# A change to a kernel

A Trainium2 kernel in Tile for eight cores. Each change is traced through the code before it is run; then its result is given, and at the end why.

## The inputs

From the reference program:

~~~python
D_MODEL = 2048
BATCH = 1
SEQ = 256
DEPTH = 1
D_MIX = D_MODEL
A_WIDTH = D_MIX // 2
A_HEADS = 8
A_HEAD_DIM = A_WIDTH // A_HEADS
IDX_HEADS = 16
IDX_DIM = 64
TOPK_MAX = 256
Q_BLOCK = 64
B_WIDTH = D_MIX - A_WIDTH
B_HEADS = 4
B_KEY_WIDTH = B_WIDTH // 2
B_DK = B_KEY_WIDTH // B_HEADS
B_DV = B_WIDTH // B_HEADS
GATE_RANK = 16
GATE_TEMP = 16.0
CHUNK = 64
NUM_BUCKETS = 32
MAX_DISTANCE = 128
EPS = 1e-6
IN_WIDTHS = (A_WIDTH, A_WIDTH, A_WIDTH, A_WIDTH,
             IDX_HEADS * IDX_DIM, IDX_DIM, IDX_HEADS,
             B_KEY_WIDTH, B_KEY_WIDTH, B_WIDTH, B_WIDTH,
             GATE_RANK)
IN_COLS = sum(IN_WIDTHS)
kernel_name = "hymba_dsa_gla_adaln_trunk"
_drawn_inputs = setup_float32
def setup_float32(seed: int = 0) -> dict:
    key = jax.random.key(0)
    ks = jax.random.split(key, 12)
    f32 = jnp.float32
    nrm = lambda k, shape, s: jax.random.normal(k, shape, f32) * s
    return {
        "x": nrm(ks[0], (BATCH, SEQ, D_MODEL), 1.0),
        "c": nrm(ks[1], (BATCH, D_MODEL), 1.0),
        "w_ada": nrm(ks[2], (DEPTH, D_MODEL, 3 * D_MODEL), 0.5 * D_MODEL ** -0.5),
        "b_ada": nrm(ks[3], (DEPTH, 3 * D_MODEL), 0.02),
        "norm_g": 1.0 + nrm(ks[4], (DEPTH, D_MODEL), 0.02),
        "w_in": nrm(ks[5], (DEPTH, D_MODEL, IN_COLS), D_MODEL ** -0.5),
        "w_alpha_up": nrm(ks[6], (DEPTH, GATE_RANK, B_KEY_WIDTH), GATE_RANK ** -0.5),
        "b_alpha": nrm(ks[7], (DEPTH, B_KEY_WIDTH), 0.02),
        "gla_g": 1.0 + nrm(ks[8], (DEPTH, B_DV), 0.02),
        "w_out": nrm(ks[9], (DEPTH, D_MIX, D_MODEL), D_MIX ** -0.5),
        "rel_bias": nrm(ks[10], (NUM_BUCKETS, A_HEADS), 0.5),
        "final_g": 1.0 + nrm(ks[11], (D_MODEL,), 0.02),
    }
def setup_float32(seed=0):
    import zlib
    import numpy as np
    out = dict(_drawn_inputs(seed))
    spreads = {}
    factors = {'b_ada': 3.811,
     'norm_g': 7.565,
     'b_alpha': 30.617,
     'gla_g': 33.376,
     'rel_bias': 3.618,
     'final_g': 8.644}
    for name, (base, spread) in spreads.items():
        noise = np.random.default_rng([zlib.crc32(name.encode()), seed]).standard_normal(out[name].shape)
        drawn = base * np.exp(spread * noise) if base else spread * noise
        out[name] = __import__('jax').numpy.asarray(drawn.astype(out[name].dtype))
    for name, factor in factors.items():
        out[name] = (out[name] * factor).astype(out[name].dtype)
    return out
def setup_inputs():
    return {k: jnp.asarray(v).astype(jnp.bfloat16) for k, v in setup_float32(0).items()}
~~~

## The kernel

This version passes the check below.

~~~python
import math
import numpy as np
from concourse import bass, mybir
from concourse import libnrt as L
BF = mybir.dt.bfloat16
F32 = mybir.dt.float32
SYNC = mybir.DependencyInfo(mybir.DependencyClass.Sync, mybir.DependencyReason.DATA)
ACT = mybir.ActivationFunctionType
OP = mybir.AluOpType
AX = mybir.AxisListType
GROUPS = [list(range(8))]
EIGHT = ("core_a", "core_b", "hbm")
NEG = -(2.0 ** 100)
TAKEN = -(2.0 ** 127)
CLAMP = 16.0 * 80.0
def input_shard_spec():
    return {
        "x": (None, None, EIGHT),
        "norm_g": (None, EIGHT),
        "w_alpha_up": (None, None, ("core_a", "core_b")),
        "b_alpha": (None, ("core_a", "core_b")),
        "gla_g": (None, "hbm"),
        "w_out": (None, None, EIGHT),
        "rel_bias": (None, EIGHT),
        "final_g": (EIGHT,),
    }
def bucket_bounds():
    d = np.arange(256)
    df = np.maximum(d, 1).astype(np.float32)
    large = 16 + (np.log(df / np.float32(16)) / np.float32(math.log(8.0)) * np.float32(16)).astype(np.int32)
    large = np.minimum(large, 31)
    return np.where(d < 16, d, large)
def onehot_table():
    b = bucket_bounds()
    t = np.zeros((33, 384), np.float32)
    for j in range(383):
        d = 255 - j
        if d >= 0:
            t[b[d], j] = 1.0
        else:
            t[32, j] = 1.0
    return t
def selection_table():
    t = np.zeros((128, 32), np.float32)
    for p in range(128):
        t[p, p % 32] = 1.0
    return t
def head_table():
    t = np.zeros((16, 16), np.float32)
    for c in range(4):
        for e in range(2):
            for g in range(2):
                t[4 * (2 * g + c // 2) + 2 * (c % 2) + e, 4 * c + 2 * g + e] = 1.0
    return t
def causal_table():
    t = np.where(np.arange(256)[None, :] <= np.arange(256)[:, None], 0.0, NEG).astype(np.float32)
    return t.reshape(2, 8, 16, 256).transpose(1, 0, 2, 3).reshape(256, 256).astype(mybir.dt.np(BF))
def decay_table():
    tri = np.zeros((128, 128), np.float32)
    for c in (0, 64):
        tri[c:c + 64, c:c + 64] = -np.triu(np.ones((64, 64)))
    mid, last = tri[:, [31, 95]], tri[:, [63, 127]]
    return np.concatenate([tri - np.repeat(mid, 64, axis=1), last - mid, last, mid], axis=1)
def packed_table():
    t = np.zeros((8, 128, 184), np.float32)
    t[:, :, 0:32] = selection_table()
    t[:, :, 32:166] = decay_table()
    t[:, 0:16, 166:182] = head_table()
    t[0::2, :, 182] = 128.0 ** -0.5
    t[1::2, :, 182] = 1.0
    for r in range(8):
        t[r, 2 * (r // 2):2 * (r // 2) + 2, 183] = 1.0 / 256.0
    return t.reshape(1024, 184)
def peer(arm, r):
    phys = L.logical_to_physical_core_id(arm.logical - arm.logical % 8 + r, arm.node_id_4)
    pa = L.PhysicalAddress.from_phys(phys, node_id=arm.node_id_4)
    return dict(pid=pa.pnc, routing_id=pa.rid, dma_engine_mask=L.get_dma_mask_from_physical(arm.pa.phys, phys))
def arrivals(arm, r):
    phys = L.logical_to_physical_core_id(arm.logical - arm.logical % 8 + r, arm.node_id_4)
    return L.get_dma_mask_from_physical(phys, arm.pa.phys).bit_count()
def kernel(tc, ins, outs):
    nc = tc.nc
    with (
        tc.sbuf_pool(name="sb", bufs=1) as sb,
        tc.tile_pool(name="ps", bufs=8, space=bass.MemoryType.PSUM) as ps,
        tc.tile_pool(name="dr", bufs=1, space=bass.MemoryType.DRAM) as dr,
    ):
        body(tc, nc, ins, outs[0], sb, ps, dr)
def body(tc, nc, ins, out, sb, ps, dr):
    pid = nc.sync.partition_id()
    pid_ve = nc.vector.partition_id()
    par = pid % 2
    pair = pid // 2
    PE, DVE, ACTE, POOL, SP = (nc.tensor, nc.vector, nc.scalar, nc.gpsimd, nc.sync)
    onehot_d = nc.inline_tensor(onehot_table().astype(mybir.dt.np(BF)), name="onehot_tab")
    pack_d = nc.inline_tensor(packed_table(), name="pack_tab")
    causal_d = nc.inline_tensor(causal_table(), name="causal_tab")
    def bank(name):
        return ps.tile([128, 512], F32, name=name, tag="b")
    def bank16(name):
        return ps.tile([128, 1024], BF, name=name, tag="b")
    def tile(name, shape, dt=F32):
        return sb.tile(shape, dt, name=name)
    modc = tile("modc", [128, 4])
    hown = tile("hown", [128, 2, 256], BF)
    hT = [tile(f"hT{b}", [128, 8, 256], BF) for b in range(2)]
    ssx = tile("ssx", [128, 2])
    ssxall = tile("ssxall", [128, 8, 2])
    zst = tile("zst", [128, 8, 2, 2, 16])
    zq8 = tile("zq8", [128, 8, 64])
    ikst = tile("ikst", [128, 32])
    bast = tile("bast", [32, 32], BF)
    ikall = tile("ikall", [128, 8, 2, 16])
    baall = tile("baall", [32, 8, 2, 16], BF)
    zbst = tile("zbst", [128, 2, 256], BF)
    zrx = tile("zrx", [128, 2, 256], BF)
    wsl = tile("wsl", [128, 2, 96], BF)
    sp = tile("sp", [96, 8, 32])
    spall = tile("spall", [96, 8, 32])
    qk = tile("qk", [128, 2, 256], BF)
    vst = tile("vst", [128, 2, 256], BF)
    vv = tile("vv", [128, 2, 2, 128], BF)
    xst = tile("xst", [128, 2, 256], BF)
    qk = tile("qk", [128, 2, 256], BF)
    gg = tile("gg", [128, 2, 256])
    msk = tile("msk", [32, 256], BF)
    mall = tile("mall", [128, 2, 256], BF)
    ssrow = tile("ssrow", [1, 256], BF)
    ssall = tile("ssall", [8, 256], BF)
    mixb = tile("mixb", [128, 256], BF)
    mixball = [tile(f"mixball{t}", [128, 8, 128], BF) for t in range(2)]
    mixa = tile("mixa", [128, 2, 128], BF)
    mixaall = [tile(f"mixaall{t}", [128, 8, 128], BF) for t in range(2)]
    zall = [tile(f"zall{t}", [128, 8, 256], BF) for t in range(2)]
    zssall = [tile(f"zssall{t}", [128, 8, 2]) for t in range(2)]
    shared = [t[:] for t in (ssxall, *hT, spall, zq8, ikall, baall, zrx, qk, vv, mall, ssall, *mixball, *mixaall, *zall, *zssall)]
    E = mybir.EngineType
    with (
        tc.manual_schedule(engines={E.PE, E.DVE, E.Activation, E.Pool, E.SP}),
        tc.collective(replica_groups=GROUPS, shared_outs=shared, sems=21) as cc,
    ):
        (S_XS, S_H0, S_H1, S_WS, S_Z, S_ZB, S_X, S_V, S_M, S_SS, S_MB0, S_MB1, S_MA0, S_MA1, S_O0, S_O1, S_Q0, S_Q1, S_IK, S_BA, LOC) = cc.sems
        sent = {r: 0 for r in range(8)}
        LINC = POOL.remote_dma_broadcast_local_sem_inc
        def bcast(dst, src, sem, **pat):
            for r in range(8):
                sent[r] += LINC
            return cc.remote_dma_broadcast_einops(dst, src, remote_sem=sem, local_sem=LOC, **pat)
        def exchange(sem, bufs, sends, wait=True):
            for arm in tc.SwitchCoreId([E.Pool], n=128):
                me = arm.logical % 8
                n = 0
                for r, dst, src in sends(me):
                    to = peer(arm, r)
                    cc.remote_dma(dst, src, remote_sem=sem, local_sem=LOC, **to)
                    n += to["dma_engine_mask"].bit_count()
                if arm.logical < 8:
                    sent[me] += n
                if wait:
                    arrived(arm, sem, bufs, sends)
        def arrived(arm, sem, bufs, sends):
            me = arm.logical % 8
            total = sum(arrivals(arm, s) for s in range(8) for r, _, _ in sends(s) if r == me)
            if total:
                cc.wait_inc(sem, total, acquire=bufs)
        def await_all(sem, bufs, sends):
            for arm in tc.SwitchCoreId([E.Pool], n=128):
                arrived(arm, sem, bufs, sends)
        flow = []
        def paced(inst, depth=5):
            if len(flow) >= depth:
                tc.add_manual_dep(inst.ins, flow[-depth], SYNC, reason="bounded number of loads in flight")
            flow.append(inst.ins.name)
        x_sb = tile("x_sb", [128, 2, 256], BF)
        crow = tile("crow", [16, 128], BF)
        brow = tile("brow", [1, 3, 256], BF)
        gcol = tile("gcol", [128, 2], BF)
        onehot = tile("onehot", [33, 384], BF)
        relb = tile("relb", [32, 1], BF)
        ACTE.dma_start(out=crow[:], in_=ins["c"][0].rearrange("(k p) -> k p", p=128))
        ACTE.dma_start(out=x_sb[:], in_=ins["x"][0].rearrange("(t p) d -> p t d", p=128))
        ACTE.preload_act_table_set("natural_log_exp_and_others")
        w_ada = ins["w_ada"][0].rearrange("(k p) c -> p k c", p=128)
        w_in = ins["w_in"][0].rearrange("(k p) c -> p k c", p=128)
        w_in_b = ins["w_in"][0].rearrange("(r b p) c -> p b r c", b=2, p=128)
        wss = tile("wss", [128, 16, 2, 256], BF)
        for kk in range(0, 16, 4):
            for j in range(2):
                paced(SP.dma_start(out=wss[:, kk:kk + 4, j, :],
                                   in_=w_ada[:, kk:kk + 4, bass.ds(pid * 256 + 2048 * j, 256)]), 5)
            if kk == 0:
                SP.dma_start(out=brow[:], in_=ins["b_ada"].rearrange("o (j c) -> o j c", j=3)[:, :, bass.ds(pid * 256, 256)])
            if kk == 4:
                SP.dma_start(out=gcol[:], in_=ins["norm_g"][0].rearrange("(k p) -> p k", p=128))
        SP.dma_start(out=wsl[:, :, 0:80], in_=w_in[:, bass.ds(pid * 2, 2), 5120:5200])
        SP.dma_start(out=wsl[:, :, 80:96], in_=w_in[:, bass.ds(pid * 2, 2), 8272:8288])
        ones = tile("ones", [128, 128], BF)
        DVE.memset(ones[:], 1.0)
        ones32 = tile("ones32", [128, 128])
        DVE.memset(ones32[:], 1.0)
        eps = tile("eps", [128, 1])
        DVE.memset(eps[:], 1e-6)
        qbias = tile("qbias", [128, 1])
        DVE.memset(qbias[:], -0.5 * math.log(128.0))
        ident = tile("ident", [128, 128], BF)
        POOL.affine_select(out=ident[:], in_=ones[:], pattern=[[-1, 128]], compare_op=OP.is_equal, fill=0.0,
                           base=0, channel_multiplier=1)
        relw = tile("relw", [33, 128], BF)
        POOL.memset(relw[:], NEG)
        walpha = tile("walpha", [33, 128], BF)
        POOL.memset(walpha[0:32], 0.0)
        ident32 = tile("ident32", [128, 128])
        DVE.tensor_copy(out=ident32[:], in_=ident[:])
        sq = tile("sq", [128, 2, 256], BF)
        for t in range(2):
            ACTE.activation(sq[:, t, :], x_sb[:, t, :], ACT.Square, accum_out=ssx[:, t:t + 1])
        cc.wait_inc(S_XS, bcast(ssxall[:], ssx[:], S_XS, repeat="R p f -> S p R f"), acquire=[ssxall[:]])
        for t in range(2):
            POOL.memset(zall[t][:], 0.0)
        wz, wx, wv, wy, wg, wo = (tile(n, [128, 16, 256], BF) for n in ("wz", "wx", "wv", "wy", "wg", "wo"))
        def load(dst, off, ks=(0, 4, 8, 12)):
            for k in ks:
                paced(SP.dma_start(out=dst[:, k:k + 4, :], in_=w_in_b[:, k // 8, k % 8:k % 8 + 4, bass.ds(off, 256)]))
        wz_off = pair * 256 + par * 1104 + 4096
        load(wz, wz_off, (0, 4, 8))
        csig = tile("csig", [16, 128])
        ACTE.activation(csig[:], crow[:], ACT.Exp, scale=-1.0)
        DVE.tensor_scalar(csig[:], csig[:], 1.0, None, OP.add)
        DVE.reciprocal(csig[:], csig[:])
        cact_r = tile("cact_r", [16, 128], BF)
        DVE.tensor_tensor(cact_r[:], csig[:], crow[:], OP.mult)
        pxt = bank16("pxt")
        for t in range(2):
            for b in range(2):
                PE.transpose(pxt[:, 256 * b + 128 * t:256 * b + 128 * (t + 1)], x_sb[:, t, 128 * b:128 * (b + 1)], ident[:])
        pcg = bank16("pcg")
        PE.transpose(pcg[:, 0:16], cact_r[:], ident[0:16, 0:16])
        cT = tile("cT", [128, 16], BF)
        DVE.tensor_copy(out=cT[:], in_=pcg[:, 0:16])
        pmod = bank("pmod")
        warm = bank("warm")
        def mod_cols(ks):
            for k in ks:
                for j in range(2):
                    for h in range(2):
                        c = 2 * j + h
                        PE.matmul(pmod[:, c:c + 1], lhsT=wss[:, k, j, 128 * h:128 * (h + 1)], rhs=cT[:, k:k + 1],
                                  start=(k == 0 and c == 0), stop=(k == 15 and c == 3))
                if k == 3:
                    for j in range(2):
                        for h in range(2):
                            PE.matmul(pmod[:, 2 * j + h:2 * j + h + 1], lhsT=brow[0:1, j, 128 * h:128 * (h + 1)],
                                      rhs=ones[0:1, 0:1], start=False, stop=False)
        def awake(n):
            for w in range(n):
                PE.matmul(warm[:], lhsT=wss[:, w, 0, 0:128], rhs=wss[:, w].rearrange("p a b -> p (a b)"), start=True, stop=True)
        mod_cols(range(0, 8))
        rsx = tile("rsx", [128, 2])
        rdg = tile("rdg", [128, 2, 128])
        rbc = tile("rbc", [128, 256])
        uT = tile("uT", [128, 2, 256])
        DVE.tensor_reduce(rsx[:], ssxall[:].rearrange("p r t -> p t r"), AX.X, OP.add)
        ACTE.activation(rsx[:], rsx[:], ACT.Ln, scale=1.0 / 2048, bias=eps[:, 0:1])
        ACTE.activation(rsx[:], rsx[:], ACT.Exp, scale=-0.5)
        for t in range(2):
            DVE.tensor_scalar(rdg[:, t, :], ident32[:], rsx[:, t:t + 1], None, OP.mult)
        prb = bank("prb")
        PE.matmul(prb[:, 0:256], lhsT=ones32[:], rhs=rdg[:].rearrange("p a b -> p (a b)"), start=True, stop=True)
        DVE.tensor_copy(out=rbc[:], in_=prb[:, 0:256])
        DVE.tensor_tensor(uT[:], pxt[:, 0:512].rearrange("p (b c) -> p b c", b=2),
                          rbc[:].unsqueeze(1).to_broadcast([128, 2, 256]), OP.mult)
        mod_cols(range(8, 12))
        awake(2)
        mod_cols(range(12, 16))
        DVE.scalar_tensor_tensor(out=modc[:, 0:2], in0=pmod[:, 2:4], scalar=1.0, in1=gcol[:], op0=OP.add, op1=OP.mult)
        DVE.tensor_copy(out=modc[:, 2:4], in_=pmod[:, 0:2])
        gates = {}
        def after(inst, gate):
            tc.add_manual_dep(inst.ins, gates[gate].ins.name, SYNC, reason="leave the queues to the exchange")
        DVE.tensor_scalar(hown[:, 0, :], uT[:, 0, :], modc[:, 0:1], modc[:, 2:3], OP.mult, OP.add)
        gates["h"] = ACTE.activation(hown[:, 1, :], uT[:, 1, :], ACT.Identity, bias=modc[:, 3:4], scale=modc[:, 1:2])
        for b in range(2):
            sem = (S_H0, S_H1)[b]
            cc.wait_inc(sem, bcast(hT[b][:], hown[:, b, :], sem, repeat="R p f -> S p R f"), acquire=[hT[b][:]])
        ACTE.dma_start(out=relb[:], in_=ins["rel_bias"][:, :])
        pack = tile("pack", [128, 184])
        causal = tile("causal", [32, 256], BF)
        glag = tile("glag", [128, 1], BF)
        fgb = tile("fgb", [128, 256], BF)
        ACTE.dma_start(out=onehot[:], in_=onehot_d[:, :])
        ACTE.dma_start(out=walpha[32:33, :], in_=ins["b_alpha"][:, :])
        ACTE.dma_start(out=glag[:], in_=ins["gla_g"].rearrange("o p -> p o"))
        ACTE.dma_start(out=walpha[16:32, :], in_=ins["w_alpha_up"][0])
        def by_rank(a):
            return a.rearrange("p (t r q) -> p r t q", t=2, r=8)
        awake(6)
        psm = bank("psm")
        for b in range(2):
            PE.matmul(psm[0:96, 0:256], lhsT=wsl[:, b, :], rhs=hown[:, b, :], start=(b == 0), stop=(b == 1))
        gates["s"] = DVE.tensor_copy(out=sp[:].rearrange("p r (t q) -> p r t q", t=2), in_=by_rank(psm[0:96, 0:256]))
        awake(1)
        cc.wait_inc(S_WS, bcast(spall[:], sp[:].rearrange("p r f -> p (r f)"), S_WS, rearrange="R p (S f) -> S p R f"), acquire=[spall[:]])
        POOL.tensor_copy(out=relw[0:32, :], in_=relb[:].to_broadcast([32, 128]))
        smc = tile("smc", [96, 32])
        DVE.tensor_reduce(smc[:], spall[:].rearrange("p r f -> p f r"), AX.X, OP.add)
        iwq = tile("iwq", [16, 32])
        for e in range(2):
            DVE.tensor_copy(out=ikst[64 * e:64 * (e + 1), :], in_=smc[0:64, :])
        DVE.tensor_copy(out=bast[:], in_=smc[64:96, :])
        gates["b"] = DVE.tensor_copy(out=iwq[:], in_=smc[64:80, :])
        cc.wait_inc(S_IK, bcast(ikall[:].rearrange("p r t q -> p r (t q)"), ikst[:], S_IK, repeat="R p f -> S p R f"), acquire=[ikall[:]])
        cc.wait_inc(S_BA, bcast(baall[:].rearrange("p r t q -> p r (t q)"), bast[:], S_BA, repeat="R p f -> S p R f"), acquire=[baall[:]])
        sel, ntri, hsel, xscale = pack[:, 0:32], pack[:, 32:166], pack[0:16, 166:182], pack[:, 182:183]
        brep = tile("brep", [128, 384], BF)
        bd = dr.tile([128, 384], BF, name="bd")
        wv_off = pair * 256 + par * 4176 + 2048
        held = SP.dma_start(out=wz[:, 12:16, :], in_=w_in_b[:, 1, 4:8, bass.ds(wz_off, 256)])
        after(held, "h")
        paced(held)
        held = SP.dma_start(out=wv[:, 0:4, :], in_=w_in_b[:, 0, 0:4, bass.ds(wv_off, 256)])
        after(held, "s")
        paced(held)
        load(wv, wv_off, (4,))
        SP.dma_start(out=pack[:], in_=pack_d[bass.ds(pid * 128, 128), :])
        SP.dma_start(out=causal[:], in_=causal_d[bass.ds(pid * 32, 32), :])
        held = SP.dma_start(out=wv[:, 8:12, :], in_=w_in_b[:, 1, 0:4, bass.ds(wv_off, 256)])
        after(held, "b")
        paced(held)
        def hk(k):
            return hT[k // 8][:, k % 8, :]
        def columns(ps_of, w, js, ks):
            for k in ks:
                for j in js:
                    p, first, last = ps_of(j)
                    PE.matmul(p, lhsT=w[:, k, 128 * j:128 * (j + 1)], rhs=hk(k),
                              start=(k == 0 and first), stop=(k == 15 and last))
        pz = [bank("pz0"), bank("pz1")]
        z_of = lambda j: (pz[j][:, 0:256], True, True)
        columns(z_of, wz, (0, 1), range(0, 12))
        pb = bank("pb")
        PE.matmul(pb[:, 0:384], lhsT=relw[:], rhs=onehot[:], start=True, stop=True)
        columns(z_of, wz, (0, 1), range(12, 16))
        ACTE.copy(out=zst[:, :, 0], in_=by_rank(pz[0][:, 0:256]))
        gates["z"] = DVE.tensor_copy(out=zst[:, :, 1], in_=by_rank(pz[1][:, 0:256]))
        ACTE.copy(out=zbst[:, 0], in_=pz[0][:, 0:256])
        DVE.tensor_copy(out=zbst[:, 1], in_=pz[1][:, 0:256])
        ACTE.copy(out=brep[:], in_=pb[:, 0:384])
        baT = tile("baT", [33, 2, 8, 16], BF)
        POOL.memset(baT[32:33], 1.0)
        ACTE.copy(out=baT[0:32], in_=baall[:].rearrange("p r t q -> p t r q"))
        def zb_sends(me):
            p, i = me // 2, me % 2
            return [(2 * (2 * (p % 2) + j) + e, zrx[:, p // 2], zbst[:, j])
                    for j in range(2) for e in range(2)] if i == 1 else []
        cc.wait_inc(S_Z, bcast(zq8[:], zst[:].rearrange("p r j t q -> p (r j t q)"), S_Z, rearrange="R p (S f) -> S p R f"),
                    acquire=[zq8[:]])
        exchange(S_ZB, [zrx[:]], zb_sends)
        held = SP.dma_start(out=wv[:, 12:16, :], in_=w_in_b[:, 1, 4:8, bass.ds(wv_off, 256)])
        after(held, "z")
        paced(held)
        load(wx, pair * 256 + par * 1024)
        pv = bank("pv")
        def v_proj(ks):
            for k in ks:
                for t in range(2):
                    PE.matmul(pv[:, 256 * t:256 * (t + 1)], lhsT=hk(k)[:, 128 * t:128 * (t + 1)], rhs=wv[:, k, :],
                              start=(k == 0 and t == 0), stop=(k == 15 and t == 1))
        v_proj(range(0, 5))
        v_proj(range(5, 8))
        piw = bank("piw")
        for c in range(4):
            PE.matmul(piw[32 * c:32 * (c + 1), 0:4], lhsT=iwq[:], rhs=hsel[:, 4 * c:4 * (c + 1)],
                      start=True, stop=True)
        ppre = bank("ppre")
        for t in range(2):
            s = slice(128 * t, 128 * (t + 1))
            PE.matmul(ppre[:, s], lhsT=baT[:, t].rearrange("p r q -> p (r q)"), rhs=walpha[:], start=(t == 0), stop=(t == 1))
        meanw = tile("meanw", [8, 128], BF)
        zq = tile("zq", [128, 4, 64])
        DVE.tensor_copy(out=zq[:], in_=zq8[:].rearrange("p (a b) f -> p a b f", b=2)[:, :, 0, :])
        iwp = tile("iwp", [128, 4])
        DVE.tensor_copy(out=iwp[:], in_=piw[:, 0:4])
        POOL.tensor_copy(out=meanw[:], in_=pack[0:8, 183:184].to_broadcast([8, 128]))
        rl = tile("rl", [128, 4, 256])
        psc = [bank(f"psc{i}") for i in range(4)]
        for g in range(2):
            for e in range(2):
                PE.matmul(psc[2 * g + e][:, 0:256], lhsT=zq[64 * e:64 * (e + 1), 2 * g:2 * g + 2, :].rearrange("p a b -> p (a b)"),
                          rhs=ikall[64 * e:64 * (e + 1)].rearrange("p r t q -> p t r q"), start=True, stop=True)
        la = tile("la", [128, 256])
        lr = tile("lr", [128, 256])
        lm = tile("lm", [128, 256])
        ACTE.activation(la[:], ppre[:, 0:256], ACT.Abs)
        ACTE.activation(la[:], la[:], ACT.Exp, scale=-1.0)
        acc = tile("acc", [128, 256])
        DVE.tensor_scalar(acc[:], psc[0][:, 0:256], 0.0, iwp[:, 0:1], OP.max, OP.mult)
        for i in (1, 2, 3):
            ACTE.activation(rl[:, i, :], psc[i][:, 0:256], ACT.Relu)
            DVE.scalar_tensor_tensor(out=acc[:], in0=rl[:, i, :], scalar=iwp[:, i:i + 1], in1=acc[:], op0=OP.mult, op1=OP.add)
        ACTE.activation(lr[:], ppre[:, 0:256], ACT.Relu, scale=-1.0)
        ACTE.activation(la[:], la[:], ACT.Ln, bias=1.0)
        POOL.tensor_tensor(lm[:], la[:], lr[:], OP.add)
        v_proj(range(8, 14))
        psel = bank("psel")
        PE.matmul(psel[0:32, 0:256], lhsT=ident[0:32, 0:32], rhs=causal[:], start=True, stop=False)
        PE.matmul(psel[0:32, 0:256], lhsT=sel, rhs=acc[:], start=False, stop=True)
        pbc = bank("pbc")
        for t in range(2):
            PE.matmul(pbc[:, 134 * t:134 * (t + 1)], lhsT=lm[:, 128 * t:128 * (t + 1)], rhs=ntri, start=True, stop=True)
        v_proj(range(14, 16))
        def load_wy(j, off, ks):
            for k in ks:
                yield SP.dma_start(out=wy[:, k:k + 4, 128 * j:128 * (j + 1)],
                                   in_=w_in_b[:, k // 8, k % 8:k % 8 + 4, bass.ds(pid * 128 + off, 128)])
        for inst in load_wy(1, 7248, (0, 4, 8, 12)):
            paced(inst)
        SP.dma_start(out=bd[:], in_=brep[:])
        for k in range(0, 16, 4):
            paced(SP.dma_start(out=wg[:, k:k + 4, :], in_=w_ada[:, k:k + 4, bass.ds(pid * 256 + 4096, 256)]))
        tb = tile("tb", [128, 256], BF)
        skew = bd[:].rearrange("p j -> (p j)")[127:127 + 383 * 128].rearrange("(p j) -> p j", j=383)
        SP.dma_start(out=tb[:], in_=skew[:, 0:256])
        SP.dma_start(out=fgb[:], in_=ins["final_g"].rearrange("(o p) -> o p", o=1).to_broadcast([128, 256]))
        for inst in load_wy(0, 3072, (0, 4)):
            paced(inst, 4)
        bc = tile("bc", [128, 2, 134])
        dd = tile("dd", [128, 2, 128])
        ACTE.copy(out=bc[:], in_=pbc[:, 0:268].rearrange("p (a b) -> p a b", a=2))
        work = tile("work", [32, 256])
        top = tile("top", [32, 8, 8])
        for i in range(8):
            src = work[:] if i else psel[0:32, 0:256]
            DVE.max(out=top[:, i, :], in_=src)
            DVE.match_replace(out=work[:], in_to_replace=top[:, i, :], in_values=src, imm_value=TAKEN)
            if i == 0:
                DVE.tensor_scalar(dd[:], bc[:, :, 0:128], CLAMP, -CLAMP, OP.min, OP.max)
        DVE.tensor_scalar(msk[:], work[:], TAKEN, NEG, OP.not_equal, OP.mult)
        wlm = tile("wlm", [128, 3, 2, 2])
        def v_sends(me):
            p, i = me // 2, me % 2
            return [(2 * p + j, vv[:, i, t, :], vst[:, t, 128 * j:128 * (j + 1)]) for j in range(2) for t in range(2)]
        ACTE.activation(wlm[:].rearrange("p w t c -> p t w c"), bc[:, :, 128:134].rearrange("p t (w c) -> p t w c", w=3), ACT.Exp, scale=1.0 / 16)
        wl = wlm[:].rearrange("p w t c -> p w (t c)")
        ddf = dd[:].rearrange("p a b -> p (a b)")
        eq = tile("eq", [128, 256])
        ek = tile("ek", [128, 256])
        qt = tile("qt", [128, 256], BF)
        kd = tile("kd", [128, 384], BF)
        qd = tile("qd", [128, 256], BF)
        kt = tile("kt", [128, 256], BF)
        ACTE.activation(ek[:], ddf, ACT.Exp, scale=-1.0 / 16)
        ACTE.activation(eq[:], ddf, ACT.Exp, scale=1.0 / 16, bias=qbias[:, 0:1])
        POOL.tensor_tensor(kt[:], ek[:], zrx[:, 1], OP.mult)
        POOL.tensor_tensor(qt[:], eq[:], zrx[:, 0], OP.mult)
        ACTE.copy(out=vst[:], in_=pv[:].rearrange("p (j t) -> p j t", j=2))
        wk = tile("wk", [128, 2, 2])
        ACTE.activation(wk[:, 0, 0:1], wlm[:, 0, 0, 0:1], ACT.Copy, scale=wlm[:, 1, 0, 1:2])
        ACTE.copy(out=wk[:, 0, 1:2], in_=wlm[:, 0, 0, 1:2])
        ACTE.activation(wk[:, 1, :], wk[:, 0, :], ACT.Copy, scale=wlm[:, 1, 1, 0:1])
        exchange(S_V, [vv[:]], v_sends, wait=False)
        kd_w = ((0, wk[:, 0, 0:1]), (1, wk[:, 0, 1:2]), (0, wk[:, 1, 0:1]), (1, wk[:, 1, 1:2]), (0, wl[:, 0, 0:1]), (2, wl[:, 0, 2:3]))
        for n, (j, w) in enumerate(kd_w):
            if n < 4:
                ACTE.activation(kd[:, 64 * n:64 * (n + 1)], kt[:, 64 * j:64 * (j + 1)], ACT.Copy, scale=w)
            else:
                POOL.tensor_scalar(kd[:, 64 * n:64 * (n + 1)], kt[:, 64 * j:64 * (j + 1)], w, None, OP.mult)
        for j in range(1, 4):
            c = slice(64 * j, 64 * (j + 1))
            ACTE.activation(qd[:, c], qt[:, c], ACT.Copy, scale=wl[:, 2, j:j + 1])
        px = [bank("px0"), bank("px1")]
        x_of = lambda j: (px[j][:, 0:256], True, True)
        await_all(S_V, [vv[:]], v_sends)
        columns(x_of, wx, (0, 1), range(0, 12))
        pkt = bank16("pkt")
        for n in range(2):
            PE.transpose(pkt[:, 128 * n:128 * (n + 1)], kd[:, 128 * n:128 * (n + 1)], ident[:])
            PE.transpose(pkt[0:64, 256 + 128 * n:384 + 128 * n], kd[:, 256 + 64 * n:320 + 64 * n], ident[:])
        pat = bank("pat")
        for t in range(2):
            s = slice(128 * t, 128 * (t + 1))
            PE.matmul(pat[:, s], lhsT=kt[:, s], rhs=qt[:, s], start=True, stop=True)
        ktT = tile("ktT", [128, 4, 128], BF)
        atf = tile("atf", [128, 2, 128], BF)
        ACTE.copy(out=ktT[:, 0:2], in_=pkt[:, 0:256].rearrange("p (a b) -> p a b", a=2))
        ACTE.copy(out=ktT[0:64, 2:4], in_=pkt[0:64, 256:512].rearrange("p (a b) -> p a b", a=2))
        ACTE.copy(out=atf[:], in_=pat[:, 0:256].rearrange("p (a b) -> p a b", a=2))
        atm = tile("atm", [128, 2, 128], BF)
        for t in range(2):
            POOL.affine_select(out=atm[:, t, :], in_=atf[:, t, :], pattern=[[1, 128]], compare_op=OP.is_ge, fill=0.0,
                               base=0, channel_multiplier=-1)
        POOL.memset(atm[0:64, :, 64:128], 0.0)
        columns(x_of, wx, (0, 1), range(12, 15))
        gcf = tile("gcf", [128, 1])
        stm = tile("stm", [128, 3, 128], BF)
        pu = bank("pu")
        PE.matmul(pu[:, 0:128], lhsT=ktT[0:64, 2, :], rhs=vv[0:64, 1, 0, :], start=True, stop=False)
        PE.matmul(pu[:, 128:256], lhsT=ktT[:, 0, :], rhs=vv[:, 1, 0, :], start=False, stop=False)
        PE.matmul(pu[:, 256:384], lhsT=ktT[:, 1, :], rhs=vv[:, 1, 0, :], start=False, stop=False)
        PE.matmul(pu[:, 256:384], lhsT=ktT[0:64, 3, :], rhs=vv[0:64, 1, 1, :], start=False, stop=True)
        ACTE.copy(out=stm[:], in_=pu[:, 0:384].rearrange("p (a b) -> p a b", a=3))
        ACTE.copy(out=gcf[:], in_=glag[:])
        columns(x_of, wx, (0, 1), range(15, 16))
        ACTE.activation(xst[:, 0, :], px[0][:, 0:256], ACT.Copy, scale=xscale)
        DVE.tensor_scalar(xst[:, 1, :], px[1][:, 0:256], xscale, None, OP.mult)
        def x_sends(me):
            p, i = me // 2, me % 2
            return [(2 * p + j, qk[:, i, :], xst[:, j, :]) for j in range(2)]
        inc = sum(bcast(mall[:, t, :], msk[16 * t:16 * (t + 1), :], S_M, repeat="R q s -> S (R q) s") for t in range(2))
        exchange(S_X, [qk[:]], x_sends, wait=False)
        py1 = bank("py1")
        y_of = lambda j: (py1[:, 0:256], True, True)
        sge = tile("sge", [128, 2, 256])
        def silu(p, j, c):
            ACTE.activation(sge[:, j, c], p, ACT.Exp, scale=-1.0)
            ACTE.activation(sge[:, j, c], sge[:, j, c], ACT.Ln, bias=1.0)
            ACTE.activation(sge[:, j, c], sge[:, j, c], ACT.Exp, scale=-1.0)
        columns(y_of, wy, (1,), range(0, 2))
        po = bank("po")
        for t in range(2):
            s = slice(128 * t, 128 * (t + 1))
            PE.matmul(po[:, s], lhsT=vv[:, 1, t, :], rhs=atm[:, t, :], start=(t == 0), stop=False)
        for j in (1, 2, 3):
            s = slice(64 * j, 64 * (j + 1))
            PE.matmul(po[:, s], lhsT=stm[:, j - 1, :], rhs=qd[:, s], start=False, stop=(j == 3))
        osq = tile("osq", [128, 256], BF)
        og = tile("og", [128, 256])
        ACTE.activation(osq[:], po[:, 0:256], ACT.Square)
        columns(y_of, wy, (1,), range(2, 7))
        pss = bank("pss")
        gates["x"] = PE.matmul(pss[0:1, 0:256], lhsT=ones[:, 0:1], rhs=osq[:], start=True, stop=True)
        for n, inst in enumerate(load_wy(0, 3072, (8, 12))):
            if n == 0:
                after(inst, "x")
            paced(inst, 4)
        gates["ss"] = ACTE.copy(out=ssrow[:], in_=pss[0:1, 0:256])
        inc_ss = bcast(ssall[:], ssrow[:], S_SS, repeat="R p f -> S (R p) f")
        await_all(S_X, [qk[:]], x_sends)
        cc.wait_inc(S_M, inc, acquire=[mall[:]])
        cc.wait_inc(S_SS, inc_ss, acquire=[ssall[:]])
        tbm = tile("tbm", [128, 2, 256], BF)
        DVE.tensor_tensor(tbm[:, 0, 0:128], mall[:, 0, 0:128], tb[:, 128:256], OP.add)
        DVE.tensor_tensor(tbm[:, 1, :], mall[:, 1, :], tb[:], OP.add)
        py0 = [bank("py00"), bank("py01")]
        def y0(t, ks):
            for k in ks:
                PE.matmul(py0[t][:, 0:128], lhsT=wy[:, k, 0:128], rhs=hk(k)[:, 128 * t:128 * (t + 1)],
                          start=(k == 0), stop=(k == 15))
        nmx = tile("nmx", [128, 2])
        sm = tile("sm", [128, 2])
        pr = tile("pr", [128, 384], BF)
        dg = tile("dg", [128, 2, 128], BF)
        pT = tile("pT", [128, 384], BF)
        lsl = [slice(0, 128), slice(128, 384)]
        plg = [bank("plg0"), bank("plg1")]
        def logits(t):
            n = 128 * (t + 1)
            PE.matmul(plg[t][:, 0:n], lhsT=ident[:], rhs=tbm[:, t, 0:n], start=True, stop=False)
            PE.matmul(plg[t][:, 0:n], lhsT=qk[:, 0, 128 * t:128 * (t + 1)], rhs=qk[:, 1, 0:n], start=False, stop=True)
        def weights(t):
            n = 128 * (t + 1)
            DVE.tensor_reduce(nmx[:, t:t + 1], plg[t][:, 0:n], AX.X, OP.max, negate=True)
            ACTE.activation(pr[:, lsl[t]], plg[t][:, 0:n], ACT.Exp, bias=nmx[:, t:t + 1], accum_out=sm[:, t:t + 1])
        def inverse(t):
            DVE.reciprocal(sm[:, t:t + 1], sm[:, t:t + 1])
            DVE.tensor_scalar(dg[:, t, :], ident[:], sm[:, t:t + 1], None, OP.mult)
        pgt = bank("pgt")
        def gate_columns(ks):
            for k in ks:
                for h in range(2):
                    PE.matmul(pgt[:, h:h + 1], lhsT=wg[:, k, 128 * h:128 * (h + 1)], rhs=cT[:, k:k + 1],
                              start=(k == 0 and h == 0), stop=False)
        ppt = [bank("ppt0"), bank("ppt1")]
        poa = [bank("poa0"), bank("poa1")]
        def turn(t, copy):
            n = 128 * (t + 1)
            for b in range(t + 1):
                PE.matmul(ppt[t][:, 128 * b:128 * (b + 1)], lhsT=pr[:, 128 * (t + b):128 * (t + b + 1)], rhs=dg[:, t, :],
                          start=(b == 0), stop=(b == t))
            copy(out=pT[:, lsl[t]], in_=ppt[t][:, 0:n])
        def apply(t):
            for b in range(t + 1):
                PE.matmul(poa[t][:, 0:128], lhsT=vv[:, 0, b, :], rhs=pT[:, 128 * (t + b):128 * (t + b + 1)],
                          start=(b == 0), stop=(b == t))
        def mix(t):
            c = slice(128 * t, 128 * (t + 1))
            DVE.tensor_tensor(gg[:, 0, c], py0[t][:, 0:128], sge[:, 0, c], OP.mult)
            DVE.tensor_tensor(mixa[:, t, :], poa[t][:, 0:128], gg[:, 0, c], OP.mult)
        def gated(k, n=4, eng=DVE):
            eng.tensor_tensor(wog[:, k:k + n, :], wo[:, k:k + n, :], gbc[:].unsqueeze(1).to_broadcast([128, n, 256]), OP.mult)
        c0 = slice(0, 128)
        c1 = slice(128, 256)
        rr = tile("rr", [128, 256])
        gtc = tile("gtc", [128, 2])
        gdg = tile("gdg", [128, 2, 128], BF)
        gbc = tile("gbc", [128, 256], BF)
        wog = tile("wog", [128, 16, 256], BF)
        columns(y_of, wy, (1,), range(7, 16))
        gate_columns(range(0, 10))
        pms = bank("pms")
        PE.matmul(pms[:, 0:256], lhsT=meanw[:], rhs=ssall[:], start=True, stop=True)
        logits(0)
        logits(1)
        gate_columns(range(10, 16))
        for h in range(2):
            PE.matmul(pgt[:, h:h + 1], lhsT=brow[0:1, 2, 128 * h:128 * (h + 1)], rhs=ones[0:1, 0:1],
                      start=False, stop=(h == 1))
        ACTE.activation(sge[:, 1], py1[:, 0:256], ACT.Exp, scale=-1.0)
        ACTE.activation(sge[:, 1], sge[:, 1], ACT.Ln, bias=1.0)
        ACTE.activation(rr[:], pms[:, 0:256], ACT.Ln, bias=eps[:, 0:1])
        ACTE.activation(rr[:], rr[:], ACT.Exp, scale=-0.5)
        ACTE.copy(out=gtc[:], in_=pgt[:, 0:2])
        weights(0)
        ACTE.activation(sge[:, 1], sge[:, 1], ACT.Exp, scale=-1.0)
        weights(1)
        DVE.scalar_tensor_tensor(out=og[:], in0=po[:, 0:256], scalar=gcf[:, 0:1], in1=rr[:], op0=OP.mult, op1=OP.mult)
        DVE.reciprocal(sm[:, 0:1], sm[:, 0:1])
        DVE.tensor_tensor(gg[:, 1, :], py1[:, 0:256], og[:], OP.mult)
        for h in range(2):
            POOL.tensor_scalar(gdg[:, h, :], ident[:], gtc[:, h:h + 1], None, OP.mult)
        DVE.tensor_scalar(dg[:, 0, :], ident[:], sm[:, 0:1], None, OP.mult)
        def spread(t):
            c = slice(128 * t, 128 * (t + 1))
            return bcast(mixball[t][:], mixb[:, c], (S_MB0, S_MB1)[t], repeat="R p f -> S p R f")
        def mixed(t):
            return bcast(mixaall[t][:], mixa[:, t, :], (S_MA0, S_MA1)[t], repeat="R p f -> S p R f")
        gates["mb"] = DVE.tensor_tensor(mixb[:], gg[:, 1, :], sge[:, 1, :], OP.mult)
        inc_b0 = spread(0)
        y0(0, range(0, 14))
        wo_v = ins["w_out"][0].rearrange("(k p) c -> p k c", p=128)
        for k, n in ((8, 4), (12, 4), (0, 4), (4, 2), (6, 2)):
            inst = SP.dma_start(out=wo[:, k:k + n, :], in_=wo_v[:, k:k + n, :])
            if k == 8:
                after(inst, "ss")
            if k == 4:
                after(inst, "mb")
            paced(inst, 4)
        y0(0, range(14, 16))
        y0(1, range(0, 4))
        ACTE.activation(sge[:, 0, c0], py0[0][:, 0:128], ACT.Exp, scale=-1.0)
        ACTE.activation(sge[:, 0, c0], sge[:, 0, c0], ACT.Ln, bias=1.0)
        pg = bank("pg")
        PE.matmul(pg[:, 0:256], lhsT=ones[:], rhs=gdg[:].rearrange("p a b -> p (a b)"), start=True, stop=True)
        ACTE.copy(out=gbc[:], in_=pg[:, 0:256])
        turn(0, ACTE.copy)
        ACTE.activation(sge[:, 0, c0], sge[:, 0, c0], ACT.Exp, scale=-1.0)
        inverse(1)
        y0(1, range(4, 14))
        turn(1, ACTE.copy)
        y0(1, range(14, 16))
        apply(0)
        pyo = [[bank(f"pyo{t}{h}") for h in range(2)] for t in range(2)]
        halves = [slice(0, 128), slice(128, 256)]
        def wo_x(t):
            for h in range(2):
                PE.matmul(pyo[t][h][:, 0:128], lhsT=ident[:], rhs=x_sb[:, t, halves[h]], start=True, stop=False)
        wo_x(0)
        def wo_b(t, rs=range(8)):
            for r in rs:
                for h in range(2):
                    PE.matmul(pyo[t][h][:, 0:128], lhsT=mixball[t][:, r, :], rhs=wog[:, 8 + r, halves[h]], start=False, stop=False)
        wo_x(1)
        gated(14, 2, POOL)
        gated(8, 2)
        DVE.tensor_tensor(gg[:, 0, c0], py0[0][:, 0:128], sge[:, 0, c0], OP.mult)
        gated(10, 2)
        cc.wait_inc(S_MB0, inc_b0, acquire=[mixball[0][:]])
        wo_b(0, range(0, 4))
        apply(1)
        DVE.tensor_tensor(mixa[:, 0, :], poa[0][:, 0:128], gg[:, 0, c0], OP.mult)
        gated(12, 2)
        inc_a0 = mixed(0)
        inc_b1 = spread(1)
        silu(py0[1][:, 0:128], 0, c1)
        gated(0)
        DVE.tensor_tensor(gg[:, 0, c1], py0[1][:, 0:128], sge[:, 0, c1], OP.mult)
        gated(4, 2)
        gated(6, 2)
        DVE.tensor_tensor(mixa[:, 1, :], poa[1][:, 0:128], gg[:, 0, c1], OP.mult)
        inc_a1 = mixed(1)
        cc.wait_inc(S_MA0, inc_a0, acquire=[mixaall[0][:]])
        cc.wait_inc(S_MB1, inc_b1, acquire=[mixball[1][:]])
        cc.wait_inc(S_MA1, inc_a1, acquire=[mixaall[1][:]])
        def wo_a(t, parts):
            for rs, hs in parts:
                for h in hs:
                    for r in rs:
                        PE.matmul(pyo[t][h][:, 0:128], lhsT=mixaall[t][:, r, :], rhs=wog[:, r, halves[h]], start=False, stop=(r == 7))
        zss = tile("zss", [128, 2, 2])
        zsq = tile("zsq", [128, 256], BF)
        fs = tile("fs", [128, 2])
        res = tile("res", [128, 2, 2048], BF)
        out_v = out[0].rearrange("(t p) d -> p t d", p=128)
        def o_sends(t, hs=(0, 1)):
            return lambda me: [(0, zall[t][:, me, halves[h]], zall[t][:, 0, halves[h]]) for h in hs] if me else []
        def scaled(t, h):
            DVE.tensor_tensor(zall[t][:, 0, halves[h]], pyo[t][h][:, 0:128], fgb[:, halves[h]], OP.mult)
        def send(t, h):
            exchange((S_O0, S_O1)[t], [zall[t][:]], o_sends(t, (h,)), wait=False)
        def gather(t, h):
            scaled(t, h)
            send(t, h)
        def squares(t, h):
            ACTE.activation(zsq[:, halves[h]], pyo[t][h][:, 0:128], ACT.Square, accum_out=zss[:, t, h:h + 1])
        def sums(t):
            return bcast(zssall[t][:], zss[:, t, :], (S_Q0, S_Q1)[t], repeat="R p f -> S p R f")
        def scale_of(t):
            DVE.tensor_reduce(fs[:, t:t + 1], zssall[t][:].rearrange("p r h -> p (r h)"), AX.X, OP.add)
            ACTE.activation(fs[:, t:t + 1], fs[:, t:t + 1], ACT.Ln, scale=1.0 / 2048, bias=eps[:, 0:1])
            ACTE.activation(fs[:, t:t + 1], fs[:, t:t + 1], ACT.Exp, scale=-0.5)
        def result(t, a, n, m):
            r_v = res[:, t, :].rearrange("p (r c) -> p r c", r=8)
            f = fs[:, t:t + 1]
            DVE.tensor_scalar(r_v[:, a:a + n], zall[t][:, a:a + n], f, None, OP.mult)
            if m:
                ACTE.activation(r_v[:, a + n:a + n + m], zall[t][:, a + n:a + n + m], ACT.Copy, scale=f)
            SP.dma_start(out=out_v[:, t, 256 * a:256 * (a + n + m)], in_=res[:, t, 256 * a:256 * (a + n + m)])
        wo_b(0, range(4, 8))
        wo_a(0, ((range(0, 4), (0, 1)), (range(4, 8), (0,)), (range(4, 8), (1,))))
        wo_b(1)
        wo_a(1, ((range(0, 8), (0,)), (range(0, 8), (1,))))
        for h in range(2):
            gather(0, h)
            squares(0, h)
        cc.wait_inc(S_Q0, sums(0), acquire=[zssall[0][:]])
        scale_of(0)
        gather(1, 0)
        squares(1, 0)
        await_all(S_O0, [zall[0][:]], o_sends(0))
        gather(1, 1)
        squares(1, 1)
        result(0, 0, 4, 0)
        cc.wait_inc(S_Q1, sums(1), acquire=[zssall[1][:]])
        result(0, 4, 4, 0)
        scale_of(1)
        await_all(S_O1, [zall[1][:]], o_sends(1))
        result(1, 0, 2, 0)
        result(1, 2, 2, 0)
        result(1, 4, 1, 1)
        result(1, 6, 2, 0)
        for arm in tc.SwitchCoreId([E.Pool], n=128):
            cc.wait_inc(LOC, sent[arm.logical % 8], block_collective=True)
~~~

## The check

Each version is built for the chip and then run in the instruction-level simulator with its race detector on. The run must end, and the outputs must be finite and agree with the reference within bounds. A version can fail by a data race, a semaphore race, a deadlock, NaN or inf, wrong values, a read of memory that it has not written, or a refusal by the build. The simulator fills memory that was never written with NaN and refuses most reads of bytes that still belong to an earlier tile. Tile gives a tile its slot at its first write; tiles of one tag take their slots in the order in which the code first writes them, while other ready work may be reordered; a deadlock over slots is found when the kernel is built.

## Change 1, to the kernel above

~~~diff
--- before.py
+++ after.py
@@ -610,13 +610,13 @@
         ACTE.activation(rr[:], rr[:], ACT.Exp, scale=-0.5)
         ACTE.copy(out=gtc[:], in_=pgt[:, 0:2])
         weights(0)
+        ACTE.activation(gdg[:, 1, :], ident[:], ACT.Copy, scale=gtc[:, 1:2])
         ACTE.activation(sge[:, 1], sge[:, 1], ACT.Exp, scale=-1.0)
         weights(1)
         DVE.scalar_tensor_tensor(out=og[:], in0=po[:, 0:256], scalar=gcf[:, 0:1], in1=rr[:], op0=OP.mult, op1=OP.mult)
         DVE.reciprocal(sm[:, 0:1], sm[:, 0:1])
         DVE.tensor_tensor(gg[:, 1, :], py1[:, 0:256], og[:], OP.mult)
-        for h in range(2):
-            POOL.tensor_scalar(gdg[:, h, :], ident[:], gtc[:, h:h + 1], None, OP.mult)
+        POOL.tensor_scalar(gdg[:, 0, :], ident[:], gtc[:, 0:1], None, OP.mult)
         DVE.tensor_scalar(dg[:, 0, :], ident[:], sm[:, 0:1], None, OP.mult)
         def spread(t):
             c = slice(128 * t, 128 * (t + 1))
@@ -637,10 +637,10 @@
         y0(0, range(14, 16))
         y0(1, range(0, 4))
         ACTE.activation(sge[:, 0, c0], py0[0][:, 0:128], ACT.Exp, scale=-1.0)
-        ACTE.activation(sge[:, 0, c0], sge[:, 0, c0], ACT.Ln, bias=1.0)
         pg = bank("pg")
         PE.matmul(pg[:, 0:256], lhsT=ones[:], rhs=gdg[:].rearrange("p a b -> p (a b)"), start=True, stop=True)
         ACTE.copy(out=gbc[:], in_=pg[:, 0:256])
+        ACTE.activation(sge[:, 0, c0], sge[:, 0, c0], ACT.Ln, bias=1.0)
         turn(0, ACTE.copy)
         ACTE.activation(sge[:, 0, c0], sge[:, 0, c0], ACT.Exp, scale=-1.0)
         inverse(1)
@@ -662,20 +662,21 @@
         gated(14, 2, POOL)
         gated(8, 2)
         DVE.tensor_tensor(gg[:, 0, c0], py0[0][:, 0:128], sge[:, 0, c0], OP.mult)
+        cc.wait_inc(S_MB0, inc_b0, acquire=[mixball[0][:]])
+        DVE.tensor_tensor(mixa[:, 0, :], poa[0][:, 0:128], gg[:, 0, c0], OP.mult)
         gated(10, 2)
-        cc.wait_inc(S_MB0, inc_b0, acquire=[mixball[0][:]])
         wo_b(0, range(0, 4))
         apply(1)
-        DVE.tensor_tensor(mixa[:, 0, :], poa[0][:, 0:128], gg[:, 0, c0], OP.mult)
         gated(12, 2)
         inc_a0 = mixed(0)
         inc_b1 = spread(1)
+        gated(2, 2, POOL)
         silu(py0[1][:, 0:128], 0, c1)
-        gated(0)
+        gated(0, 2)
         DVE.tensor_tensor(gg[:, 0, c1], py0[1][:, 0:128], sge[:, 0, c1], OP.mult)
         gated(4, 2)
+        DVE.tensor_tensor(mixa[:, 1, :], poa[1][:, 0:128], gg[:, 0, c1], OP.mult)
         gated(6, 2)
-        DVE.tensor_tensor(mixa[:, 1, :], poa[1][:, 0:128], gg[:, 0, c1], OP.mult)
         inc_a1 = mixed(1)
         cc.wait_inc(S_MA0, inc_a0, acquire=[mixaall[0][:]])
         cc.wait_inc(S_MB1, inc_b1, acquire=[mixball[1][:]])
~~~

### Trace

1. Hunks in order.
 a. Adds `ACTE.activation(gdg[:, 1, :], ident[:], ACT.Copy, scale=gtc[:, 1:2])` after `weights(0)`. The Pool loop over `h` becomes one `POOL.tensor_scalar` for `gdg[:, 0, :]`.
 b. Moves the in-place Ln of `sge[:, 0, c0]` behind the copy of bank `pg` into `gbc`.
 c. Moves `cc.wait_inc(S_MB0, ...)` ahead of `gated(10, 2)`, and `mixa[:, 0, :]` ahead of `gated(10, 2)`, `wo_b` and `apply(1)`.
 d. Splits `gated(0)` (n=4) into `gated(2, 2, POOL)` and `gated(0, 2)`. The Pool part stands before `silu`.
 e. Moves `mixa[:, 1, :]` ahead of `gated(6, 2)`.
 No tile, tag, shape or semaphore is new.

2. Is the new ACT instruction legal? The input is `ident`, bf16 [128,128] in SBUF. The output slice is bf16 [128,128] in SBUF. The scale is `gtc[:, 1:2]`, fp32 [128,1]. The Trainium skill's ScalarE page lets the scale be a per-partition pointer and computes in fp32. Element (p, q) becomes ident times gtc[p,1] rounded to bf16, the value that the removed Pool trip h=1 gave. Copy is a filler function that the same page places in every table set, so no wrong table can be met.

3. Who writes `gtc` first? `ACTE.copy(out=gtc[:], in_=pgt[:, 0:2])` stands before `weights(0)`, after the last `pgt` matmul (h=1, stop). Program order alone would not prove the data visible, but this is a tracked tile access, so Tile adds the semaphore. The Pool read of column 0 has the same producer. Halves h=0 and h=1 of `gdg` are disjoint and both precede the `pg` matmul in the code; PE therefore waits for ACT and Pool. Coverage is 2 of 2.

4. Can the ACT addition make a cycle? It needs `gtc` and `ident`. It sits behind `weights(0)`, whose Exp needs only `logits(0)` and the DVE reduce. Nothing on that path needs `gdg`. The `pg` matmul comes much later on PE.

5. Does moving Ln break the `sge` chain? The order is now Exp from `py0[0]`, copy of `pg`, Ln, `turn(0, ACTE.copy)`, Exp. The three steps keep their order. The reader `gg[:, 0, c0]` on DVE comes after all three. The `pg` copy waits for a matmul on PE that waits for `gdg`, `ones` and a bank, none of which waits for Ln. `turn(0)` follows `pg` on PE. No loop forms here.

6. Is `poa[0]` complete at the earlier `mixa[:, 0, :]`? `apply(0)` for t=0 has the single trip b=0, start and stop both true, and stands before `wo_x(0)`. `gg[:, 0, c0]` is the DVE line just before the moved wait. Both producers precede the read, and `inc_a0 = mixed(0)` still follows it. The `S_MB0` wait is a collective wait on Pool; `mixa` touches no `mixball`, so DVE is not held by it.

7. What does `wo_b(0, range(0, 4))` read? `wog` rows 8 to 11, written by `gated(8, 2)` and `gated(10, 2)`, both still above it, and `mixball[0]`, acquired above. The wait keeps its count `inc_b0`. On Pool the order stays `spread(0)`, `gated(14, 2, POOL)`, wait, `mixed(0)`, `spread(1)`. Every core has sent `spread(0)` before its own wait, so no core waits on an unsent message.

8. Are all `wog` rows written? First: 0–1 by DVE `gated(0, 2)`. Middle: 2–3 by Pool, 4–5 and 6–7 by DVE. Last: 8–13 by DVE, 14–15 by Pool. That is 16 of 16, all ahead of `wo_a`, which reads rows 0–7. Pool and DVE write disjoint rows. The Pool operands `wo`, `gbc`, `wog` are SBUF, so the no-PSUM rule holds.

9. Could Pool stall on `gated(2, 2, POOL)`? It needs `gbc` and rows 2–3, from the load `(0, 4)`. SP's loads are paced by earlier loads and gated on "ss" and "mb"; "mb" is a DVE write far above. None needs a later Pool instruction. `mixed(1)` follows and only runs later.

10. Does `mixa[:, 1, :]` have its inputs, and do banks still turn over? `apply(1)` and `gg[:, 0, c1]` both precede it. First writes stay in the order `pg`, `ppt0`, `ppt1`, `poa0`, four `pyo`, `poa1`. At `poa1` the tiles possibly live are `py00`, `py01`, `poa0` and four `pyo`, seven of eight; `pg`, `ppt0`, `ppt1` are finished by ACT copies that do not need `apply(1)`. The earlier `mixa` read releases `poa0` sooner. `mixed(1)` comes after the write.

11. Weighing: no fault was found. The riskiest access is the PE read of `gdg` half 1, now from ACT; it is closed by the ACT write standing before the `pg` matmul, with `gtc` copied above. The forecast is a pass.

Verdict before the run: it passes the check (chance of passing: 94 in 100).

### Result

The version passed the check.

## Why change 1 passed

A near version read memory that it had not written, or went out of bounds:

~~~text
concourse.bass_interp.WorkerFailure: Worker process crashed during simulation: 3 (exit code 1), 4 (exit code 1), 5 (exit code 1), 7 (exit code 1), 8 (exit code 1)
Worker 3 raised RuntimeError: Attempt to read data for sbuf tensor wog_2068 (id: 118) accessed memory that's uninitialized
(The other workers' errors are in this exception's `raised`, and on stderr.)
~~~

From that version to this one:

~~~diff
--- before.py
+++ after.py
@@ -664,8 +664,8 @@
         DVE.tensor_tensor(gg[:, 0, c0], py0[0][:, 0:128], sge[:, 0, c0], OP.mult)
         cc.wait_inc(S_MB0, inc_b0, acquire=[mixball[0][:]])
+        DVE.tensor_tensor(mixa[:, 0, :], poa[0][:, 0:128], gg[:, 0, c0], OP.mult)
+        gated(10, 2)
         wo_b(0, range(0, 4))
         apply(1)
-        DVE.tensor_tensor(mixa[:, 0, :], poa[0][:, 0:128], gg[:, 0, c0], OP.mult)
-        gated(10, 2)
         gated(12, 2)
         inc_a0 = mixed(0)
~~~

The weakest place is `wo_b(0, range(0, 4))`. Its trips r=0 to 3 read `wog[:, 8 + r, halves[h]]`, so rows 8 to 11. Rows 8 and 9 come from `gated(8, 2)`, and rows 10 and 11 only from `gated(10, 2)`. This version keeps `gated(10, 2)` just above `wo_b`; in the kernel before the change it also stood above it, with the wait between.

In the near version `gated(10, 2)` stood below `wo_b`, `apply(1)` and `mixa[:, 0, :]`. The matmuls for r=2 and r=3 then had no earlier write of rows 10 and 11 to depend on. Tile orders a read only behind writes traced before it; the later write becomes one that must wait for the read. The message, `wog_2068` "accessed memory that's uninitialized", fits. It names the tensor and not the rows; the diff moves no write of `wog` but `gated(10, 2)`, and the version with that call above `wo_b` passed, so the rows are 10 and 11.

The deciding rule comes from the code and the message: each row of `wog` needs its `gated` call above its first matmul.

The other moves also keep producers above consumers: `gg[:, 0, c0]` and `apply(0)` before `mixa[:, 0, :]`, both `gdg` halves before the `pg` matmul, and `gated(2, 2, POOL)` with `gated(0, 2)` before `wo_a`.

The trace in hindsight. The forecast was right. Step 7 decided it: rows 8 to 11 are read, and `gated(8, 2)` with `gated(10, 2)` stand above; the recount agrees. Step 8's 16 rows also recount.

Step 6 is false in "a collective wait on Pool": a plain `cc.wait_inc` executes nothing and holds no engine; later accesses of `mixball[0]` wait. Step 7 repeats this by placing "wait" in the Pool order and in "before its own wait". Moving that line therefore could not stall Pool at all, and both conclusions stand.

Step 11 named `gdg` as the riskiest access, while the near version's failure lay in `wog`. The pass settles the doubts about bank turnover in step 10 and a stall in step 9 for the simulator; a chip was not run.

To carry over. When scaling calls that fill slices of a buffer are reordered around matmuls that read it, list the rows each matmul group reads and check that the call writing each row stands above it in the code.
